# A change to a kernel

A Trainium2 kernel in raw Bass. Each change is traced through the code before it is run; then its result is given, and at the end why.

## The inputs

From the reference program:

~~~python
D_MODEL = 1024
BATCH = 1
SEQ = 512
DEPTH = 1
DEC_BATCH = 8
DEC_SEQ = 8
PAST_LEN = 4096
PAGE_SIZE = 128
HEAD_DIM = 64
N_HEADS_DIFF = 4
DIFF_V_DIM = 2 * HEAD_DIM
N_HEADS_DIL = 8
DIL_PAIRS = ((128, 1), (512, 4), (2048, 16))
WINDOW_MAX = 2048
Q_BLOCK = 128
D_FF = -(-8 * D_MODEL // (3 * 256)) * 256
ROPE_THETA = 10000.0
NORM_EPS = 1e-6
SUBLN_EPS = 1e-5
Q_A_COLS = N_HEADS_DIFF * 2 * HEAD_DIM
V_A_COLS = N_HEADS_DIFF * DIFF_V_DIM
QKV_B_COLS = N_HEADS_DIL * HEAD_DIM
QKV_COLS = 2 * Q_A_COLS + V_A_COLS + 3 * QKV_B_COLS
MIX_WIDTH = V_A_COLS + QKV_B_COLS
SPLIT_POINTS = (Q_A_COLS, 2 * Q_A_COLS, 2 * Q_A_COLS + V_A_COLS,
                2 * Q_A_COLS + V_A_COLS + QKV_B_COLS, 2 * Q_A_COLS + V_A_COLS + 2 * QKV_B_COLS)
SCALE = HEAD_DIM ** -0.5
kernel_name = "hymba_diff_dilated_decode_step"
_drawn_inputs = setup_inputs
def setup_inputs(seed: int = 0) -> dict:
    key = jax.random.key(seed)
    ks = jax.random.split(key, 24)
    f32 = jnp.float32
    n_pages = PAST_LEN // PAGE_SIZE
    n_pool = (5 * DEC_BATCH * n_pages + 3) // 4
    w_buf = min(WINDOW_MAX, PAST_LEN)
    def nrm(k, shape, scale=1.0):
        return scale * jax.random.normal(k, shape, f32)
    page_table = jax.random.permutation(ks[4], n_pool)[:DEC_BATCH * n_pages].reshape(DEC_BATCH, n_pages).astype(jnp.int32)
    return {
        "x_prompt": nrm(ks[0], (BATCH, SEQ, D_MODEL)),
        "x_sample": nrm(ks[1], (DEC_BATCH, DEC_SEQ, D_MODEL)),
        "cache_k_diff": nrm(ks[2], (DEPTH, n_pool, PAGE_SIZE, N_HEADS_DIFF, 2 * HEAD_DIM)),
        "cache_v_diff": nrm(ks[3], (DEPTH, n_pool, PAGE_SIZE, N_HEADS_DIFF, DIFF_V_DIM)),
        "page_table": page_table,
        "state_k_win": nrm(ks[5], (DEPTH, DEC_BATCH, w_buf, N_HEADS_DIL, HEAD_DIM)),
        "state_v_win": nrm(ks[6], (DEPTH, DEC_BATCH, w_buf, N_HEADS_DIL, HEAD_DIM)),
        "norm_attn_g": 1.0 + nrm(ks[7], (DEPTH, D_MODEL), 0.01),
        "w_in": nrm(ks[8], (DEPTH, D_MODEL, QKV_COLS), D_MODEL ** -0.5),
        "lambda_q1": nrm(ks[9], (DEPTH, HEAD_DIM), 0.1),
        "lambda_k1": nrm(ks[10], (DEPTH, HEAD_DIM), 0.1),
        "lambda_q2": nrm(ks[11], (DEPTH, HEAD_DIM), 0.1),
        "lambda_k2": nrm(ks[12], (DEPTH, HEAD_DIM), 0.1),
        "subln_g": 1.0 + nrm(ks[13], (DEPTH, DIFF_V_DIM), 0.01),
        "w_out": nrm(ks[14], (DEPTH, MIX_WIDTH, D_MODEL), MIX_WIDTH ** -0.5),
        "norm_ffn_g": 1.0 + nrm(ks[15], (DEPTH, D_MODEL), 0.01),
        "w_gate": nrm(ks[16], (DEPTH, D_MODEL, D_FF), D_MODEL ** -0.5),
        "w_up": nrm(ks[17], (DEPTH, D_MODEL, D_FF), D_MODEL ** -0.5),
        "w_down": nrm(ks[18], (DEPTH, D_FF, D_MODEL), D_FF ** -0.5),
        "norm_final_g": 1.0 + nrm(ks[19], (D_MODEL,), 0.01),
    }
def setup_inputs(seed=0):
    import zlib
    import numpy as np
    out = dict(_drawn_inputs(seed))
    spreads = {}
    factors = {'norm_attn_g': 5.638,
     'lambda_q1': 6.487,
     'lambda_k1': 8.0,
     'subln_g': 38.311,
     'norm_ffn_g': 32.178,
     'norm_final_g': 31.997,
     'lambda_q2': 8.0,
     'lambda_k2': 8.0}
    for name, (base, spread) in spreads.items():
        noise = np.random.default_rng([zlib.crc32(name.encode()), seed]).standard_normal(out[name].shape)
        drawn = base * np.exp(spread * noise) if base else spread * noise
        out[name] = __import__('jax').numpy.asarray(drawn.astype(out[name].dtype))
    for name, factor in factors.items():
        out[name] = (out[name] * factor).astype(out[name].dtype)
    return out
~~~

## The kernel

This version passes the check below. Parts that the changes do not touch are left out, as marked.

~~~python
import math
import numpy as np
import concourse.bass as bass
from concourse import mybir
F32 = mybir.dt.float32
F32R = mybir.dt.float32r
I32 = mybir.dt.int32
ALU = mybir.AluOpType
ACT = mybir.ActivationFunctionType
AX = mybir.AxisListType
ds = bass.ds
P = 128
D = 1024
KT = D // P
SEQ, DB, DT = 512, 8, 8
# ... lines 16 to 18 left out
NBLK = 5
ROWS = [P, P, P, P, NS]
PAST, PAGE, NPAGES, NPOOL = 4096, 128, 32, 320
WBUF, QKVB = 2048, 512
# ... lines 23 to 46 left out
def constants():
    c = np.zeros((P, C_END), np.float32)
    pos = np.concatenate([np.arange(SEQ), PAST + np.arange(NS) % DT]).astype(np.float32)
# ... lines 50 to 59 left out
    t, second, b = p % DT, p // 16 % 2, p // DT % 4
    for g in range(3):
        n = 4 if g < 2 else 2
        k, e = np.arange(32 * n) // n, np.arange(32 * n) % n
        keys = 16 * (32 * b[:, None] + k) + 4 * g + e if g < 2 else 16 * (96 + k) + 8 + 4 * e + b[:, None]
        c[:, C_LW + P * g:C_LW + P * g + 32 * n] = log_count(WBUF + t[:, None] - keys)
    same = t[:, None] == np.arange(32)[None, :] % DT
    c[:, C_SEL:C_SEL + 32] = same
    c[:, C_SEL + 32:C_SEL + 64] = np.where(same, 0, NEG)
    col = np.arange(MINI_W) - (NS - 2 * DT)
    own = (col[None, :] // DT == second[:, None]) & (col[None, :] >= 0)
    new = t[:, None] - col[None, :] % DT
    c[:, C_MINI:C_MINI + MINI_W] = np.where(own & (new >= 0), 0, NEG)
    c[:, C_MINI + MINI_W:C_MINI + 2 * MINI_W] = np.where(own, log_count(new), NEG)
    c[:, C_FLAGS] = p % 16 >= DT
# ... lines 75 to 77 left out
ITEMS = 2 * DB // 2
QUADS = [8] * 4 + [3] * 4
FIRST = [sum(QUADS[:it]) for it in range(ITEMS)]
KSLOTS = sum(QUADS)
LAG = 8
SLOTS = KSLOTS + LAG + 1
SCOLS = PAST + 2 * NS
WCOLS = WPAGES * P + NS
DENS = 2 * 9 + 4 * 9
def item_of(q):
    it = max(i for i in range(ITEMS) if FIRST[i] <= q)
    return it, q - FIRST[it]
def pages_of(q):
    it, g = item_of(q)
    return 2 if it >= 4 and g == 2 else 4
def is_last(q):
    it, g = item_of(q)
    return g == QUADS[it] - 1
def has_k(t):
    return 0 <= t < KSLOTS
def has_v(t):
# ... lines 99 to 104 stand in the diff
    return 9 * (it % 2) if it < 4 else 18 + 9 * (it - 4)
def half_of(it, g):
    return g // 4 if it < 4 else g // 2
def exps_at(t, i):
    for it in range(ITEMS):
        t0 = FIRST[it] + QUADS[it]
# ... lines 111 to 142 left out
def page_numbers():
    n, out = 0, {}
    for t in range(KSLOTS):
        for i in range(8):
            if i % 4 < pages_of(t):
# ... lines 148 to 151 left out
def x_order():
    out = []
    for t in range(SLOTS):
        for i in range(8):
# ... lines 156 to 159 left out
            if i == 6 and has_v(t - 1) and is_last(t - 1 - LAG):
                out.append(("o", item_of(t - 1 - LAG)[0]))
# ... lines 162 to 165 left out
def z_order():
    out = []
    for t in range(SLOTS):
        for i in range(8):
            if i == 4 and has_k(t) and is_last(t):
                out.append(("n", item_of(t)[0]))
# ... lines 172 to 201 left out
def ring_of(t):
    return 1 if t < KSLOTS else (t - KSLOTS) % 3
def key_load(q, i):
    return i | 1 if q >= FIRST[4] and pages_of(q) == 4 else i
def landings():
    seen, k_lands, v_lands = [[0] * 8 for ring in range(3)], {}, {}
    for q in range(KSLOTS):
        for i in range(8):
            if i % 4 < pages_of(q):
                seen[0][i] += key_load(q, i) == i
# ... lines 212 to 218 stand in the diff
    return k_lands, v_lands
K_LANDS, V_LANDS = landings()
PAIRS = FT // 2
BLOCK_OF = ((1, 0), (2, 3))
def product_no(n, j):
# ... lines 224 to 242 left out
def half_end(t, h):
    return PAGE_NO[t, 4 * h + pages_of(t) - 1] + 1
def build(nc, ins, outs):
    from contextlib import ExitStack
    ctx = ExitStack()
    with ctx:
# ... lines 249 to 253 left out
        def at(name, shape, offset, dt=F32):
            return nc.alloc_sbuf_tensor_at(name, shape, dt, offset=offset)
        ident = at("ident", [P, P], region(512))
# ... lines 257 to 273 left out
        pt_sb = at("pt_sb", [P, 16, 32], region(2048))
# ... lines 275 to 322 left out
        KR = region(16384)
        k_ring = at("k_ring", [P, 8, 512], KR)
        VR = region(16384)
        v_ring = at("v_ring", [P, 2, 4, 512], VR)
# ... lines 327 to 330 left out
        t_ring = at("t_ring", [P, 2, 4, 512], KT0)
        SB = region(4 * SCOLS)
        s_sb = at("s_sb", [P, SCOLS], SB)
# ... lines 334 to 412 left out
        ps = psum("ps", 8)
# ... lines 414 to 416 left out
        S = ps[:, 2, :]
        Z = [ps[:, 3, :], ps[:, 6, :]]
        X, Y, O = ps[:, 4, :], ps[:, 5, :], ps[:, 7, :]
# ... lines 420 to 436 left out
        x_full, x_free, y_full, y_free = sem("x_full"), sem("x_free"), sem("y_full"), sem("y_free")
# ... lines 438 to 441 left out
        k_landed = [sem(f"k_landed{i}") for i in range(8)]
        v_landed = [sem(f"v_landed{i}") for i in range(8)]
        t_landed = [sem(f"t_landed{i}") for i in range(8)]
# ... lines 445 to 451 left out
        pv_half = [sem("pv_half0"), sem("pv_half1")]
# ... lines 453 to 486 left out
        sk = ins["state_k_win"].rearrange("l b (p i) h d -> (l b) p i (h d)", i=16)
        sv = ins["state_v_win"].rearrange("l b (p i) h d -> (l b) p i (h d)", i=16)
        C_OUT, C_DOWN, C_ALL = 24, 32, 32 + 16
        N_CONST = 8
        def norm_bank(u, blk, q):
            if u < NBLK:
                return (tr_ps[:, q], main_ps[:, q], main_ps[:, 2 + q])[blk % 3]
            return (main_ps[:, q], main_ps[:, 2 + q], tr_ps[:, q])[blk % 2 if blk < 4 else 2]
# ... lines 495 to 506 stand in the diff
            return state[b, :, 4 * g + k, :] if pages_of(q) == 4 else state[b, 96:P, 8 + 4 * k:12 + 4 * k, :]
        def raw_count(n, par):
            return n * 8 + (16 - 8 * par)
        def state_pair(state, q, i):
            it, g = item_of(q)
# ... lines 512 to 514 left out
        def _(sp):
# ... lines 516 to 523 left out
            COPIES = 4
            rows = (WBUF - DT) // COPIES
            def shift_window(name, b, q):
                src = ins["state_" + name].rearrange("l b r h d -> (l b) r (h d)")
                dst = outs[name + "_sample"].rearrange("l b r h d -> (l b) r (h d)")
                sp.dma_start(dst[ds(b, 1), q * rows:(q + 1) * rows, :], src[ds(b, 1), DT + q * rows:DT + (q + 1) * rows, :])\
# ... lines 530 to 532 left out
            def load_x(blk):
                src = x_rows[:, blk, :] if blk < 4 else ins["x_sample"].rearrange("b t d -> (b t) d")
                sp.dma_start(x[0:ROWS[blk], blk, :], src).then_inc(x_in[blk], 16)
            for blk in range(NBLK):
                load_x(blk)
                if blk == 0:
                    sp.dma_start(g_rows[:, :], ins["norm_attn_g"].partition_broadcast(P)).then_inc(norm_in[0], 16)
                    sp.dma_start(ident[:, :], consts[:, C_ID:C_ID + P]).then_inc(norm_in[0], 16)
# ... lines 541 to 555 left out
            def c_chunk(n, j, cols, src):
# ... lines 557 to 559 left out
                sp.dma_start(c_raw[:, j, 0:cols * P].rearrange("p (k c) -> p k c", c=P), src).then_inc(w_landed[j], 16)
            ids = {}
            def load_page(keys, q, i):
                it, g = item_of(q)
                h, k = divmod(i, 4)
                n = pages_of(q)
                if it < 4:
                    if k == 0 and g % 2 == 0:
                        first = (2 * it + h) * NPAGES + 4 * g
                        ids[keys, h] = nc.values_load_multi_w_load_instructions(
# ... lines 570 to 577 stand in the diff
                    elif it >= 4:
                        src = state_pair(sk, q, i)
# ... lines 580 to 587 stand in the diff
                        last, h = t - 1, i // 4
                        sp.wait_ge(kt_done, PAGE_NO[last, i] + 1 if i % 4 < pages_of(last) else half_end(last, h))
                    load_page(True, t, i)
            def load_values(t, h):
                if t == KSLOTS:
                    sp.wait_ge(kt_done, half_end(KSLOTS - 1, h))
                elif t == KSLOTS + 1:
                    sp.wait_ge(pv_half[h], t - LAG - 1)
                elif t == KSLOTS + 2:
                    sp.wait_ge(scored if h else half_scored, KSLOTS)
# ... lines 598 to 606 stand in the diff
            def store_k(n):
                T = tile_of(n)
                sp.wait_ge(y_free, Y_NO["t", n] + 1)
                name = "k_diff_prompt" if T < 4 else "k_win_prompt"
                dst = outs[name].rearrange("l o (b p) h d -> p (l o b) (h d)", p=P)
                sp.dma_start(dst[:, :, (T % 4) * P:(T % 4 + 1) * P], k_stage[:, n % 2, :, :]).then_inc(k_stored[n % 2], 16)
            def store_group(g):
                s, keys = g // 2, g % 2 == 0
                sp.wait_ge(y_free, Y_NO["g", g] + 1)
                name, src, done = ("k", ks[:, :], ks_stored) if keys else ("v", v_s[:, s, :], v_stored)
                if s == 0:
                    sp.dma_start(outs[name + "_diff_sample"].rearrange("l b t h d -> (l b t) (h d)"), src).then_inc(done, 16)
                else:
                    dst = outs[name + "_win_sample"].rearrange("l b t h d -> (l b) t (h d)")
                    for b in range(DB):
                        sp.dma_start(dst[b, WBUF - DT:WBUF, :], src[b * DT:(b + 1) * DT, :]).then_inc(done, 16)
                if not keys:
                    dst = outs["v_diff_prompt" if s == 0 else "v_win_prompt"]
                    sp.dma_start(dst.rearrange("l o (b p) h d -> p (l o b) (h d)", p=P),
                                 v_tok[:, :, 512 * s:512 * s + 512]).then_inc(done, 16)
            def load_w_out(half, k):
                sp.dma_start(wo_sb[:, half, k:k + 2, :], w_out[:, k:k + 2, 512 * half:512 * half + 512]).then_inc(wo_in, 16)
# ... lines 629 to 664 left out
            load_values(LAG, 0)
            load_values(LAG, 1)
            for i in range(4):
                load_keys(1, i)
            for t in range(SLOTS):
                for i in range(8):
# ... lines 671 to 676 left out
                    if i == 0 and has_v(t - 1) and t < KSLOTS:
                        load_values(t, 1)
                    if i == 6 and has_v(t) and t + 1 < KSLOTS:
                        load_values(t + 1, 0)
                    if (t, i) == (KSLOTS - 1, 1):
                        load_values(KSLOTS, 0)
                    if (t, i) == (KSLOTS - 1, 4):
                        load_values(KSLOTS + 2, 0)
                        load_values(KSLOTS, 1)
                    if (t, i) == (KSLOTS - 1, 6):
                        load_values(KSLOTS + 1, 0)
                    if (t, i) == (KSLOTS, 0):
                        load_values(KSLOTS + 2, 1)
                        load_values(KSLOTS + 1, 1)
                    if i == 6 and t >= KSLOTS and has_v(t + 3):
                        load_values(t + 3, 0)
                        if not has_v(t + 4):
                            load_pair(1, 1, 0, w_up, True)
                    if (t, i) == (KSLOTS + 1, 1):
                        sp.wait_ge(e_t, KT)
                        load_pair(0, 0, 0, w_gate, True)
            sp.wait_ge(pv_items, ITEMS)
            load_x(4)
            def load_both(i, name, b):
# ... lines 701 to 786 left out
        def _(pe):
            def norm_transposes(u, blk):
# ... lines 789 to 794 left out
                for kt in range(KT):
                    src = xn if u < NBLK else xn2
# ... lines 797 to 817 left out
            def turn_tokens(n):
                T = tile_of(n)
                if kind_of(n) == 1:
                    pe.wait_ge(rope_done, rope_no(n + 1))
                    src = kT[:, T, :]
                else:
                    pe.wait_ge(feat_copied, 2 * n + 2)
                    src = feat[:, n % 2, 0:SEQ]
# ... lines 826 to 830 left out
            def turn_group(g):
                s, keys = g // 2, g % 2 == 0
# ... lines 833 to 837 left out
                for f in range(4):
                    src = (k_s if keys else vT_s)[:, 4 * s + f, :]
# ... lines 840 to 885 left out
            def turn_head(g):
# ... lines 887 to 890 left out
                pe.wait_ge(x_free, X_NO["h", g])
# ... lines 892 to 894 left out
            def main(p):
# ... lines 896 to 920 left out
                else:
                    e = p - ATTN
                    u, half = divmod(e, 2)
# ... lines 924 to 933 left out
            def out_tile(m, kk):
# ... lines 935 to 940 left out
                for k in (2 * kk, 2 * kk + 1):
                    w = slice(k * P, k * P + P)
                    if m == 0:
                        pe.wait_ge(x_free, X_NO["h", k] + 1)
# ... lines 945 to 950 left out
            def turn_back_prompt(m):
# ... lines 952 to 956 left out
                for blk in range(4):
                    last = nc.tensor.transpose(Y[:, blk * P:(blk + 1) * P], y_prompt[:, m % 2, blk * P:(blk + 1) * P],
                                               ident[:, :])
# ... lines 960 to 970 left out
            def score_keys(t, h):
                it, g = item_of(t)
                n = pages_of(t)
# ... lines 974 to 984 left out
                                                kt_sb[:, 4 * h:4 * h + n, c:c + 32], start=r % 2 == 0, stop=r % 2 == 1)
                last.then_inc(scored if h else half_scored, 1)
            def turn_probs(t):
                it, g = item_of(t - LAG)
                n = pages_of(t - LAG)
# ... lines 990 to 998 stand in the diff
                pe.wait_ge(exp_done, EXP_NO[it, 8] + 1)
                pe.wait_ge(x_free, X_NO["m", t])
                nc.tensor.transpose(X[0:NS, 0:P], s_sb[:, mini0(it):mini0(it) + NS], ident[:, :]).then_inc(x_full, 1)
# ... lines 1002 to 1019 stand in the diff
            def weigh_new_values(t):
                it = item_of(t - LAG)[0]
                s = it // 4
                pe.wait_ge(x_free, X_NO["m", t] + 1)
                pe.wait_ge(y_free, Y_NO["g", 2 * s + 1] + 1)
                for h in range(2):
                    for f in range(4):
                        last = nc.tensor.matmul(O[32 * f:32 * f + 32, P * h:P * h + P], ptm[:, 32 * f:32 * f + 32],
                                                v_s[:, s, f * P:(f + 1) * P], start=False, stop=True, skip_group_check=True)
                last.then_inc(pv_items, 1)
            def sample_out(k0):
                for k in range(k0, k0 + 4):
                    for h in range(2):
                        last = nc.tensor.matmul(Z[1][NS * h:NS * h + NS, :], oT_s[:, k, :], wo_sb[:, h, k, :],
# ... lines 1034 to 1039 left out
            def multiply(n, par, j):
# ... lines 1041 to 1049 left out
                elif j == 4:
                    pe.wait_ge(u2_kept, n + 1)
                elif j == 5:
                    pe.wait_ge(p7_kept, n + 1)
                elif j == 6:
# ... lines 1055 to 1061 left out
            def turn_output(it):
                pe.wait_ge(o_scaled, it + 1)
                pe.wait_ge(x_free, X_NO["o", it])
                nc.tensor.transpose(X[:, 0:P], o_row[:, :], ident[:, :]).then_inc(x_full, 1)
# ... lines 1066 to 1072 left out
            for t in range(SLOTS):
                for i in range(8):
                    if i == 4 and has_v(t):
                        turn_probs(t)
                    if i == 4 and has_k(t) and is_last(t):
                        score_new_keys(item_of(t)[0])
                    if i == 6 and has_v(t) and is_last(t - LAG):
# ... lines 1080 to 1120 left out
            def tok_transposes(src, m_done):
                for blk in range(NBLK):
                    r = ROWS[blk]
                    dst = tr_ps[0:r, 0, blk * P:(blk + 1) * P] if blk < 4 else tr_ps[0:r, 1, 0:P]
# ... lines 1125 to 1136 left out
            pe.wait_ge(x_free, len(X_NO))
# ... lines 1138 to 1187 left out
        def _(act):
# ... lines 1189 to 1204 left out
            def split_hi(n):
# ... lines 1206 to 1208 left out
                nc.scalar.activation(w_hi[:, n % 2, :], w_raw[:, n % 3, :], ACT.Copy).then_inc(w_hi_done, 1)
            def copy_tile(n, c):
# ... lines 1211 to 1216 left out
                if c and kind_of(n) == 2:
                    nc.scalar.activation(vT_s[:, tile_of(n), :], M[1][:, SEQ - HALF:HALF], ACT.Copy).then_inc(vs_saved, 1)
                nc.scalar.activation(feat[:, n % 2, c * HALF:(c + 1) * HALF], M[c][:, 0:HALF], ACT.Copy).then_inc(feat_copied, 1)
# ... lines 1220 to 1228 left out
            def evac_tokens(n):
                T = tile_of(n)
                act.wait_ge(y_full, Y_NO["t", n] + 1)
                src = Y.rearrange("p (b c) -> p b c", b=4)
                if kind_of(n) == 1:
                    if T >= 2:
                        act.wait_ge(k_stored[n % 2], 16 * (T // 2))
                    dst = k_stage[:, n % 2, :, :]
                else:
                    dst = v_tok[:, 0:4, T * P:(T + 1) * P]
                nc.scalar.activation(dst, src, ACT.Copy).then_inc(y_free, 1)
            def evac_group(g):
# ... lines 1241 to 1243 left out
                dst = ks[:, :] if g % 2 == 0 else v_s[:, g // 2, :]
                nc.scalar.activation(dst, Y[0:NS, :], ACT.Copy).then_inc(y_free, 1)
# ... lines 1246 to 1253 left out
            def evac_weights(u, c):
# ... lines 1255 to 1258 left out
                nc.scalar.activation(probT[:, u % 2, c, 0:n], Z[c][:, 0:n], ACT.Copy).then_inc(z_free[c], 1)
            def evac_out(T):
                act.wait_ge(pv_done, 4 * T + 4)
                nc.scalar.activation(oT[:, T, :], Y, ACT.Copy).then_inc(y_free, 1)
            def main(p):
# ... lines 1264 to 1281 left out
                elif p >= NORM:
# ... lines 1283 to 1294 left out
                    if r == 12:
                        act.wait_ge(hhi_done, 2 * (NBLK + 3))
                        for kh in range(2):
                            k = slice(4 * kh, 4 * kh + 4)
                            nc.scalar.activation(b1_h[:, k, :], h2[:, k, 0:HALF], ACT.Copy).then_inc(b1_high, 1)
# ... lines 1300 to 1307 left out
                else:
# ... lines 1309 to 1311 left out
                    u, half = divmod(e, 2)
# ... lines 1313 to 1339 left out
            def mix(g):
                act.wait_ge(scores_done, 4 * g + 4)
                act.wait_ge(x_full, X_NO["h", g] + 1)
                nc.scalar.activation(mix_h[:, g, :], X, ACT.Copy, scale=g_sub8 if g < 4 else 1.0).then_inc(mix_hi, 1)
            def out_split_hi(n):
# ... lines 1345 to 1348 left out
                elif n == 25:
                    act.wait_ge(masked, UNITS)
                nc.scalar.activation(o_hi[n % 2][:, :].rearrange("p (k c) -> p k c", c=P),
                                     wo_sb[:, m // 4, :, m % 4 * P:m % 4 * P + P], ACT.Copy).then_inc(w_hi_done, 1)
            def copy_out(m):
# ... lines 1354 to 1356 left out
                nc.scalar.activation(y_prompt[:, m % 2, :], M[m % 2], ACT.Copy).then_inc(e_copied, 1)
            def fetch_q(it):
                if it == 0:
                    act.wait_ge(q_zero, 2)
                else:
                    act.wait_ge(z_full[1], Z_NO["n", it - 1] + 1)
                    act.wait_ge(scored, FIRST[it])
                act.wait_ge(rope_s_done, 4 if it < 4 else rope_no(16))
                t0, col = 4 * (it // 4), 2 * DT * (it % 4)
                src = q_s[:, t0:t0 + 4, col:col + 2 * DT].rearrange("p f (h t) -> p h f t", h=2)
                for b in range(4):
                    for r in range(4 if it else 2):
                        nc.scalar.activation(q_st[32 * b:32 * b + 32, :, :, r, DT * b:DT * b + DT], src[32 * r:32 * r + 32],
                                             ACT.Copy)
                nat = q_nat[:, :, :].rearrange("p f (h c t) -> p h c f t", h=2, c=2)
                for c in range(2):
                    s = slice(64 * c, 64 * c + 64)
                    last = nc.scalar.activation(nat[s, :, c], src[s], ACT.Copy)
                last.then_inc(q_ready, 1)
            def evac_probs(t):
                q = t - LAG
# ... lines 1378 to 1389 stand in the diff
                if it:
                    act.wait_ge(pv_items, it)
                nc.scalar.activation(ptm[:, :], X[0:NS, 0:P], ACT.Copy).then_inc(x_free, 1)
            def exps(it, c):
                act.wait_ge(bias_done, it + 1)
                if 2 <= it < 4:
                    act.wait_ge(den_sum, it - 1)
                half, k = divmod(c, 4)
                if c == 8:
                    part, bias = s_sb[:, mini0(it):mini0(it) + NS], new_bias[:, it:it + 1]
# ... lines 1400 to 1406 stand in the diff
                        part = s_sb[:, at0:at0 + 512 * n].rearrange("p (g m) -> p g m", m=512)[:, :, P * k:P * k + P]
                nc.scalar.activation(part, part, ACT.Exp, scale=SCALE, bias=bias,
                                     accum_out=s_den[:, den0(it) + c:den0(it) + c + 1]).then_inc(exp_done, 1)
            def high_a(n, par):
                act.wait_ge(raw_in[par], raw_count(n, par))
                nc.scalar.activation(a_h[:, :, :], g_raw[:, par, :, 0:P], ACT.Copy).then_inc(form_high, 1)
            def high_s2(n):
                act.wait_ge(form_sum, sum_no(n, "S2"))
                nc.scalar.activation(s2_h[:, :, :], s2_t[:, :, :], ACT.Copy).then_inc(form_high, 1)
            def high_s3(n):
                act.wait_ge(form_sum, sum_no(n, "S3"))
                nc.scalar.activation(s3_h[:, :, :], s3_t[:, :, :], ACT.Copy).then_inc(form_high, 1)
            def high_s1(n):
                act.wait_ge(form_sum, sum_no(n, "S1"))
                nc.scalar.activation(s1_h[:, :, :], s1_t[:, :, :], ACT.Copy).then_inc(form_high, 1)
            def high_a22(n, par):
                act.wait_ge(raw_in[par], raw_count(n, par))
                nc.scalar.activation(a22_h[:, :, :], lhs(par, 1, 1), ACT.Copy).then_inc(form_high, 1)
            def high_s4(n):
                act.wait_ge(form_sum, sum_no(n, "S4"))
                nc.scalar.activation(s4_h[:, :, :], s2_t[:, :, :], ACT.Copy).then_inc(form_high, 1)
            PROMPT, SAMPLES = slice(0, SEQ - HALF), slice(SEQ - HALF, HALF)
            def high_t(t, form, cols):
                act.wait_ge(t_sum, t_sum_no(form, cols is SAMPLES))
                nc.scalar.activation(t[0][:, :, cols], t[2][:, :, cols], ACT.Copy).then_inc(t_high, 1)
            def high_b22(cols):
                act.wait_ge(hhi_done, 4 * NBLK if cols is SAMPLES else 2 * (NBLK + 4))
                nc.scalar.activation(b22[0][:, :, cols], h2[:, 4:8, HALF + cols.start:HALF + cols.stop], ACT.Copy)\
                    .then_inc(t_high, 1)
            def keep(n, par, j, dst, done):
                act.wait_ge(prod_done, product_no(n, j))
                nc.scalar.activation(dst[:, par, :], ps[:, BANKS[par][2 if j == 3 else 0], 0:HALF], ACT.Copy).then_inc(done, 1)
            def c_split_hi(n, j, half, width):
                act.wait_ge(w_landed[j], half * 16 - 240)
                act.wait_ge(w_used, n - 1)
                act.wait_ge(w_lo_done, n - 1)
                nc.scalar.activation(c_hi[j][:, 0:width], c_raw[:, j, 0:width], ACT.Copy).then_inc(w_hi_done, 1)
# ... lines 1444 to 1538 left out
            def high_act(q, j):
                act.wait_ge(prod_done, product_no(2 * PAIRS - 1, j))
                act.wait_ge(a_done, q + 1)
                nc.scalar.activation(a_hi[q][:, :, :], a[:, q, :, :], ACT.Copy).then_inc(ahi_done, 1)
# ... lines 1543 to 1564 left out
            def copy_e(e, j, chunks, first=False):
# ... lines 1566 to 1568 left out
                nc.scalar.activation(y_feat[:, j, :].rearrange("p (c n) -> p c n", c=2), main_ps[:, 2 * j:2 * j + 2, 0:HALF],
                                     ACT.Copy).then_inc(e_copied, 1)
# ... lines 1571 to 1581 left out
            def squares(cols, sums):
                for blk in range(NBLK):
# ... lines 1584 to 1588 left out
                    at0 = 2 * NBLK if sums is ss else 0
                    nc.scalar.activation(y_junk[0:r, cols], x[0:r, blk, cols], ACT.Square,
                                         accum_out=sums[0:r, at0 + blk:at0 + blk + 1]).then_inc(sumsq_done, 1)
# ... lines 1592 to 1602 left out
            for blk in (1, 3):
                nc.scalar.activation(xg_rows(blk), xg_rows(blk), ACT.Copy, scale=rstd[:, blk:blk + 1]).then_inc(y_scaled_act, 1)
        @block.vector
        def _(dve):
# ... lines 1607 to 1616 left out
            def norm_rows(u, blk):
# ... lines 1618 to 1621 left out
                dst, gain = (xn, g_rows) if u < NBLK else (xn2, g_ffn)
# ... lines 1623 to 1647 left out
            def rope(n):
                T = tile_of(n)
                dst, dst_s = (kT, k_s) if kind_of(n) else (qT, q_s)
# ... lines 1651 to 1658 left out
                V.tensor_tensor(dst[:, T, :], feat[:, n % 2, 0:SEQ], rot[:, 0:SEQ], ALU.add).then_inc(rope_done, 1)
# ... lines 1660 to 1699 left out
            def main(p):
# ... lines 1701 to 1724 left out
                elif p >= ATTN:
                    e = p - ATTN
                    u, half = divmod(e, 2)
# ... lines 1728 to 1741 left out
            def mix(g):
                dve.wait_ge(mix_hi, g + 1)
                hi = mix_h[:, g, :].bitcast(F32)
                if g < 4:
                    V.scalar_tensor_tensor(out=mix_l[:, g, :], in0=X, scalar=g_sub8, in1=hi, op0=ALU.mult, op1=ALU.subtract)\
                        .then_inc(x_free, 1)
                else:
                    V.tensor_tensor(mix_l[:, g, :], X, hi, ALU.subtract).then_inc(x_free, 1)
# ... lines 1750 to 1756 left out
            def turn_page(t, i):
                if not has_k(t) or i % 4 >= pages_of(t):
                    return
                at_load = key_load(t, i)
                dve.wait_ge(k_landed[at_load], K_LANDS[t, at_load])
                if t:
                    dve.wait_ge(scored if i >= 4 else half_scored, t)
                V.transpose(kt_sb[:, i, :], k_ring[:, i, :]).then_inc(kt_done, 1)
            def fetch_first_q():
                dve.wait_ge(q_zero, 2)
                dve.wait_ge(rope_s_done, 4)
                src = q_s[:, 0:4, 0:2 * DT].rearrange("p f (h t) -> p h f t", h=2)
                for b in range(4):
                    for r in (2, 3):
                        last = V.tensor_copy(q_st[32 * b:32 * b + 32, :, :, r, DT * b:DT * b + DT], src[32 * r:32 * r + 32])
                last.then_inc(q_ready_dve, 1)
            def keep_new_scores(t):
                it = item_of(t)[0]
                pair, s = it % 4, it // 4
                dve.wait_ge(z_full[1], Z_NO["n", it] + 1)
                if t >= LAG:
                    dve.wait_ge(x_full, X_NO["p", t] + 1)
                c = mini0(it)
                m = s * MINI_W + (NS - 2 * DT) - 2 * DT * pair
                V.tensor_tensor_reduce(out=s_sb[:, c:c + NS], in0=Z[1][:, 0:NS], in1=mini_mask[:, m:m + NS], scale=1.0,
                                       scalar=-3e38, op0=ALU.add, op1=ALU.max, accum_out=turned[:, 32:33]).then_inc(z_free[1], 1)
            def keep_scores(t):
                it, g = item_of(t)
                n = pages_of(t)
                dve.wait_ge(scored, t + 1)
                if t >= LAG:
                    dve.wait_ge(x_full, X_NO["p", t] + 1)
                if it == 4 and g == 0:
# ... lines 1790 to 1796 stand in the diff
                                                  op0=ALU.add, op1=ALU.max, accum_out=g_max[:, k, g:g + 1])
                last.then_inc(s_evac, 1)
            def blocks(a):
                return a.rearrange("p (k t) -> p k t", t=DT)
            def find_bias(it):
                dve.wait_ge(s_evac, FIRST[it] + QUADS[it])
                dve.wait_ge(z_free[1], Z_NO["n", it] + 1)
                V.tensor_reduce(top4, g_max[:, :, 0:QUADS[it]], AX.X, ALU.max).then_inc(top_step, 1)
                dve.wait_ge(top_step, 3 * it + 1)
                V.tensor_tensor(blocks(wide), top4.unsqueeze(2).to_broadcast([P, 4, DT]), blocks(sel_neg), ALU.add)\
# ... lines 1807 to 1810 left out
                V.tensor_reduce(row_max, turned, AX.X, ALU.max).then_inc(row_max_done, 1)
# ... lines 1812 to 1820 left out
                V.tensor_reduce(bias4[it % 2], blocks(spread_t), AX.X, ALU.add).then_inc(bias_done, 1)
            def sum_weights(it):
# ... lines 1823 to 1826 left out
                V.tensor_tensor(blocks(spread), den4.unsqueeze(2).to_broadcast([P, 4, DT]), blocks(sel), ALU.mult)\
# ... lines 1828 to 1831 left out
                V.tensor_reduce(s_sum, spread_t, AX.X, ALU.add).then_inc(den_step, 1)
                dve.wait_ge(den_step, 4 * it + 4)
                V.tensor_tensor(s_sum, s_sum, s_den[:, c0 + 8:c0 + 9], ALU.add).then_inc(den_sum, 1)
            def scale_output(it):
# ... lines 1836 to 1844 left out
                V.tensor_scalar(o_row[:, :], O[:, 0:P], s_fac[:, 0:1], None, ALU.mult).then_inc(o_first, 1)
                dve.wait_ge(o_first, it + 1)
                V.scalar_tensor_tensor(out=o_row[:, :], in0=O[:, P:2 * P], scalar=s_fac[:, 1:2], in1=o_row[:, :],
                                       op0=ALU.mult, op1=ALU.add).then_inc(o_scaled, 1)
            def write_output(it):
                dve.wait_ge(x_full, X_NO["o", it] + 1)
                V.tensor_copy(o_row[:, :], X[:, 0:P]).then_inc(x_free, 1)
                dve.wait_ge(x_free, X_NO["o", it] + 1)
# ... lines 1853 to 1875 left out
            def low(n, form, dst, src, high):
                dve.wait_ge(form_high, form_no(HIGHS, n, form))
                V.tensor_tensor(dst[:, :, :], src, high[:, :, :].bitcast(F32), ALU.subtract).then_inc(form_low, 1)
# ... lines 1879 to 1917 left out
            V.tensor_reduce(lam_sum, lam_prod[:, :, :], AX.X, ALU.add).then_inc(lam_step, 1)
# ... lines 1919 to 1932 left out
            for t in range(SLOTS):
                for i in range(8):
# ... lines 1935 to 1949 left out
                    if (t, i) == (KSLOTS + 7, 1):
                        dve.wait_ge(pv_half[1], KSLOTS - 2)
                        dve.wait_ge(hhi_done, 2 * (NBLK + 4))
                        sum_t3(PROMPT)
                    if (t, i) == (KSLOTS + 7, 3):
                        dve.wait_ge(pv_half[1], KSLOTS - 1)
# ... lines 1956 to 2134 left out
def kernel(**inputs):
# ... lines 2136 to 2142 left out
    for name, a in arrays.items():
        ins[name[3:]] = nc.dram_tensor(name, a.shape, mybir.dt.from_np(a.dtype), kind="ExternalInput").ap()
    for name, shape in _OUTS:
        outs[name] = nc.dram_tensor(f"out_{name}", shape, F32, kind="ExternalOutput").ap()
# ... lines 2147 to 2149 left out
~~~

## The check

Each version is built for the chip and then run in the instruction-level simulator with its race detector on. The run must end, and the outputs must be finite and agree with the reference within bounds. A version can fail by a data race, a semaphore race, a deadlock, NaN or inf, wrong values, a read of memory that it has not written, or a refusal by the build. The simulator fills memory that was never written with NaN and refuses most reads of bytes that still belong to an earlier tile.

## Change 1, to the kernel above

~~~diff
--- before.py
+++ after.py
@@ -99,6 +99,9 @@
     return 0 <= t - LAG < KSLOTS
 def col0(it, g):
     return 512 * g + (0 if it < 4 else WCOLS * ((it - 4) % 3))
+def part0(q, k):
+    it, g = item_of(q)
+    return col0(it, g) + (P * k if pages_of(q) == 4 else 64 * (2 * (k % 2) + k // 2))
 def mini0(it):
     return PAST + NS * (it % 2) if it < 4 else col0(it, 0) + WPAGES * P
 def den0(it):
@@ -212,7 +215,7 @@
                 k_lands[q, i] = 16 * seen[0][i]
     for q in range(KSLOTS):
         for i in range(8):
-            if i % 4 < pages_of(q):
+            if i < 2 or pages_of(q) == 4:
                 here = seen[ring_of(q + LAG)]
                 here[i] += 1
                 v_lands[q, i] = 16 * here[i]
@@ -495,12 +498,20 @@
         block = ctx.enter_context(nc.Block())
         def place_values(queue, q, i, src):
             h, k = divmod(i, 4)
-            n = pages_of(q)
-            if n == 4:
-                src = src.rearrange("(b j) c -> j b c", b=4)
-            rows, ring = slice(k, 32 * n, n), ring_of(q + LAG)
+            rows, ring = slice(k, P, 4), ring_of(q + LAG)
             dst = (k_ring[rows, 4 * h:4 * h + 4, :], v_ring[rows, h, :, :], t_ring[rows, h, :, :])[ring]
-            queue.dma_start(dst, src).then_inc((k_landed, v_landed, t_landed)[ring][i], 16)
+            queue.dma_start(dst, src.rearrange("(b j) c -> j b c", b=4))\
+                .then_inc((k_landed, v_landed, t_landed)[ring][i], 16)
+        def place_state(queue, q, h, x):
+            it, g = item_of(q)
+            b, ring = 2 * (it - 4) + h, ring_of(q + LAG)
+            if pages_of(q) == 4:
+                dst = (k_ring[:, 4 * h + x, :], v_ring[:, h, x, :], t_ring[:, h, x, :])[ring]
+                queue.dma_start(dst, sv[b, 32 * x:32 * x + 32, 4 * g:4 * g + 4, :])\
+                    .then_inc((k_landed, v_landed, t_landed)[ring][4 * h + x], 16)
+            else:
+                src = sv[b:b + 2, 96:P, 8 + 4 * x:12 + 4 * x, :].rearrange("h j b c -> h j (b c)")
+                queue.dma_start(v_ring[x:P:2, 0, :, :].rearrange("p b c -> p (b c)"), src, max_dma_last_dim=None).then_inc(v_landed[x], 16)
         def state_rows(state, q, i):
             it, g = item_of(q)
             b, k = 2 * (it - 4) + i // 4, i % 4
@@ -570,8 +581,8 @@
                             page_ids[0:1, first:first + 8], engines=[sp.engine], min_val=0, max_val=NPOOL - 1,
                             skip_runtime_bounds_check_because="page_table holds numbers of pages in the pool")[1]
                     src = (ck if keys else cv)[ds(ids[keys, h][4 * (g % 2) + k], 1)].squeeze(0)
-                else:
-                    src = state_rows(sk if keys else sv, q, i)
+                elif keys:
+                    src = state_rows(sk, q, i)
                 if keys:
                     if n == 2:
                         src = src.rearrange("p j c -> j p c")
@@ -580,8 +591,10 @@
                     at_first = i - (it >= 4 and n == 4)
                     sp.dma_start(k_ring[:, at_first:i + 1, :].squeeze(1) if at_first == i else k_ring[:, at_first:i + 1, :], src)\
                         .then_inc(k_landed[i], 16)
+                elif it < 4:
+                    place_values(sp, q, i, src)
                 else:
-                    place_values(sp, q, i, src)
+                    place_state(sp, q, h, k)
             def load_keys(t, i):
                 if has_k(t) and i % 4 < pages_of(t) and key_load(t, i) == i:
                     if t:
@@ -598,9 +611,10 @@
                 elif t > KSLOTS + 2:
                     sp.wait_ge(pv_half[h], t - LAG - 2)
                 elif t > LAG:
-                    sp.wait_ge(pv_half[h], t - LAG)
-                for k in range(pages_of(t - LAG)):
-                    load_page(False, t - LAG, 4 * h + k)
+                    sp.wait_ge(pv_half[1 if pages_of(t - LAG - 1) == 2 else h], t - LAG)
+                if h == 0 or pages_of(t - LAG) == 4:
+                    for k in range(pages_of(t - LAG)):
+                        load_page(False, t - LAG, 4 * h + k)
             sp.wait_ge(const_in, 16 * N_CONST)
             for i in range(8):
                 load_keys(0, i)
@@ -990,9 +1004,9 @@
                 pe.wait_ge(exp_done, EXP_NO[it, 4 * half_of(it, g) + 3] + 1)
                 if X_NO["p", t]:
                     pe.wait_ge(x_free, X_NO["p", t])
-                for k in range(4):
-                    c = col0(it, g) + 32 * n * k
-                    last = nc.tensor.transpose(X[0:32 * n, k * P:(k + 1) * P], s_sb[:, c:c + 32 * n], ident[:, :])
+                for k in range(n):
+                    c = col0(it, g) + P * k
+                    last = nc.tensor.transpose(X[:, k * P:(k + 1) * P], s_sb[:, c:c + P], ident[:, :])
                 last.then_inc(x_full, 1)
             def turn_new_probs(t):
                 it = item_of(t - LAG)[0]
@@ -1002,18 +1016,25 @@
             def weigh_values(t, h):
                 q = t - LAG
                 it, g = item_of(q)
-                rows = 32 * pages_of(q)
+                n = pages_of(q)
+                rows, at = (slice(0, P), h) if n == 4 else (slice(64 * h, 64 * h + 64), 0)
                 pe.wait_ge(x_free, X_NO["p", t] + 1)
                 if g == 0 and h == 0 and it:
                     pe.wait_ge(o_scaled, it)
                 ring = ring_of(t)
                 landed = (k_landed, v_landed, t_landed)[ring]
-                for k in range(pages_of(q)):
-                    pe.wait_ge(landed[4 * h + k], V_LANDS[q, 4 * h + k])
+                if n == 2 and h == 1:
+                    pe.wait_ge(pv_half[0], q + 1)
+                by_place = it >= 4 and n == 4
+                if not by_place:
+                    for k in range(n):
+                        pe.wait_ge(landed[4 * at + k], V_LANDS[q, 4 * at + k])
                 for b in range(4):
-                    values = (k_ring[0:rows, 4 * h + b, :], v_ring[0:rows, h, b, :], t_ring[0:rows, h, b, :])[ring]
+                    if by_place:
+                        pe.wait_ge(landed[4 * h + b], V_LANDS[q, 4 * h + b])
+                    values = (k_ring[rows, 4 * at + b, :], v_ring[rows, at, b, :], t_ring[rows, at, b, :])[ring]
                     for f in range(4):
-                        last = nc.tensor.matmul(O[32 * f:32 * f + 32, P * h:P * h + P], pt_sb[0:rows, 4 * f + b, :],
+                        last = nc.tensor.matmul(O[32 * f:32 * f + 32, P * h:P * h + P], pt_sb[rows, 4 * f + b, :],
                                                 values[:, f * P:(f + 1) * P],
                                                 start=g == 0 and b == 0 and h == 0, stop=False, skip_group_check=True)
                 last.then_inc(pv_half[h], 1)
@@ -1378,12 +1399,19 @@
                 act.wait_ge(x_full, X_NO["p", t] + 1)
                 if q:
                     act.wait_ge(pv_half[1], q)
-                r = slice(0, 32 * pages_of(q))
-                nc.scalar.activation(pt_sb[r].rearrange("p m (k t) -> p k m t", k=4),
-                                     X[r].rearrange("p (k m t) -> p k m t", k=4, t=DT), ACT.Copy).then_inc(x_free, 1)
+                into = pt_sb[:].rearrange("p m (k t) -> p k m t", k=4)
+                if pages_of(q) == 4:
+                    last = nc.scalar.activation(into, X.rearrange("p (k m t) -> p k m t", k=4, t=DT), ACT.Copy)
+                else:
+                    for h in range(2):
+                        r = slice(64 * h, 64 * h + 64)
+                        last = nc.scalar.activation(into[r, 2 * h:2 * h + 2],
+                                                    X[r, 0:2 * P].rearrange("p (k m t) -> p k m t", k=2, t=DT), ACT.Copy)
+                last.then_inc(x_free, 1)
                 if t > KSLOTS and has_v(t + 2):
-                    for k in range(pages_of(q + 2)):
-                        place_values(act, q + 2, 4 + k, state_rows(sv, q + 2, 4 + k))
+                    if pages_of(q + 2) == 4:
+                        for b in range(4):
+                            place_state(act, q + 2, 1, b)
             def evac_new_probs(t):
                 it = item_of(t - LAG)[0]
                 act.wait_ge(x_full, X_NO["m", t] + 1)
@@ -1400,7 +1428,7 @@
                 else:
                     bias = bias4[it % 2][:, k:k + 1]
                     if it >= 4 and half:
-                        at0 = col0(it, 2) + 64 * k
+                        at0 = part0(FIRST[it] + 2, k)
                         part = s_sb[:, at0:at0 + 64]
                     else:
                         at0, n = col0(it, 4 * half), 4 if it < 4 else 2
@@ -1790,7 +1818,7 @@
                     dve.wait_ge(lw_in, 16)
                 mask = lw[:, P * g:P * g + 32 * n] if it >= 4 else zero.to_broadcast([P, 32 * n])
                 for k in range(4):
-                    c = col0(it, g) + 32 * n * k
+                    c = part0(t, k)
                     last = V.tensor_tensor_reduce(out=s_sb[:, c:c + 32 * n].rearrange("p (j x) -> p j x", x=n),
                                                   in0=S[:, 32 * n * k:32 * n * (k + 1)].rearrange("p (x j) -> p j x", x=n),
                                                   in1=mask.rearrange("p (j x) -> p j x", x=n), scale=1.0, scalar=-3e38,
~~~

### Trace

1. Hunks in order.
 - `part0` is new: the `s_sb` column of quarter k, with a permuted order for 2-page quads.
 - `landings`: a 2-page quad counts only i = 0, 1.
 - `place_values` keeps only the 4-page form. `place_state` is new and writes k_ring, v_ring or t_ring, or for 2-page quads v_ring half 0.
 - `load_page`: state values go to `place_state`.
 - `load_values`: the `t > LAG` wait changes, and h = 1 of a 2-page quad loads nothing.
 - `turn_probs`: n transposes of 128 columns into X.
 - `weigh_values`: rows 64h..64h+63 of half 0 for 2-page quads, a new `pv_half[0]` wait, and waits per block.
 - `evac_probs`: two copies into pt_sb for 2-page quads, and no ACT load for them.
 - `exps` and `keep_scores` use `part0`.

2. Slot numbers. `QUADS` gives FIRST = 0, 8, 16, 24, 32, 35, 38, 41, with KSLOTS = 44 and SLOTS = 53. The 2-page quads are q = 34, 37, 40, 43, weighed at t = 42, 45, 48, 51. `ring_of` gives 1 for t = 42, then (45-44)%3 = 1, (48-44)%3 = 1, (51-44)%3 = 1. The hardcoded `v_ring` and `v_landed[x]` in `place_state` therefore match the ring for all four.

3. Does `part0` agree among its users? For n = 2, k = 0, 1, 2, 3 go to offsets 0, 128, 64, 192. `keep_scores` writes 64 columns at each, and `exps` reads 64 at the same `part0(FIRST[it] + 2, k)`. The span of 256 columns from 1024 equals the old four-by-64 span. With k = 2h + c, transposed block c holds batch h on partitions 64h..64h+63. For 4-page quads `part0` is `col0 + 128k`, the old value. Closed.

4. Does `evac_probs` put these where the matmul wants them? For h = 1 it writes `into[64:128, 2:4]` from X[64:128, 0:256], so k = 2 + c. Entries of the other batch, such as k = 2, 3 on partitions 0..63, keep finite values of the earlier quad. They feed only the output rows whose batch differs from column half h. Those rows already mixed the wrong batch's probabilities, and `scale_output` weights each half by its own `s_fac` column, whose setting is left out. Shapes are [64, 2, 16, 8] on both sides, starting at partition 0 or 64, which is legal for ScalarE. Nothing wrong is shown.

5. Value placement, 4-page state. Before: partition 4j+k, block b held p = 32b+j, i = 4g+k. Now x selects the block and the source is `sv[b, 32x:32x+32, 4g:4g+4]`, flattened onto 128 partitions as 4j+i. The bytes are the same, and the semaphore is now one per block; `by_place` waits `landed[4h + b]` before reading block b. The [32,4,512] against [128,512] pairing resembles the 2-page key load, a [4,32,512] source into [128,512]. Closed.

6. Value placement, 2-page. Row x + 2(32h + j) = 64h + 2j + x, block b, holds p = 96+j, i = 8+4x+b of batch h. The score column is 2j+x in batch h's 64. They match. Each of two DMAs adds 16 to `v_landed[0]` and `v_landed[1]`, as `landings` counts, and both halves wait on `landed[0]` and `landed[1]` because `at` is 0. Closed.

7. Is the PE order inside a 2-page quad sound? Half 1 waits `pv_half[0] >= q + 1`, so its row tile at 64 starts after the row tile at 0 has finished. That closes the same-bank hazard which the Trainium skill's PSUM page states for two different row tiles. The next pt_sb write waits `pv_half[1]`, hence both halves.

8. What frees v_ring half 0? Both halves of a 2-page quad now read it: `v_ring[rows, at, b, :]` with at = 0, rows 0..63 for h = 0 and 64..127 for h = 1. Any later load of half 0 has to follow `pv_half[1]`, not only `pv_half[0]`.
 - t = 43 (q = 35) follows q = 34, with 2 pages. The changed branch waits `pv_half[1] >= 35`, so q = 34 is wholly done. Closed.
 - t = 45 (q = 37) follows t = 43, a 4-page quad. `pv_half[0] >= 36` covers its half 0 reads, and half 1 is not written. Closed.
 - t = 48 (q = 40) takes the unchanged branch `elif t > KSLOTS + 2: sp.wait_ge(pv_half[h], t - LAG - 2)`. With h = 0 that is `pv_half[0] >= 38`. The ring's previous user is t = 45, q = 37, a 2-page quad. The wait says only that q = 37's half 0 matmuls finished.

9. Could another wait hold SP back? `load_values(48, 0)` is issued at (t, i) = (45, 6) by `if i == 6 and t >= KSLOTS and has_v(t + 3)`. At that moment q = 37's h = 1 matmuls are let go by `pe.wait_ge(pv_half[0], q + 1)`, that is, by the same value 38. They read v_ring[64:128, 0, :, :]. The two DMAs of q = 40 write `v_ring[x:P:2, 0, :, :]` for x = 0 and 1, covering all 128 partitions, 64..127 included. The printed SP waits before that point include those on `kt_done`, `scored`, `pv_half` at 36 and `e_t`; none needs `pv_half[1] >= 38`. Lines 671 to 676 are left out and show no such wait. The DMA and the PE stream run independently, so nothing shown orders the write after the read.

10. Before the change the same wait was enough, since h = 1 read v_ring half 1 and its reload waited `pv_half[1]`. The move into half 0 takes that away. t = 51 (q = 43) repeats the fault against t = 48 (q = 40): `pv_half[0] >= 41`, while q = 40's h = 1 still reads half 0. The chip's timing may leave the values right because the DMA has latency, but the accesses are unordered on any schedule.

11. Remaining places. The ACT loads of h = 1 skip 2-page quads, as half 0's load brings both batches. The added wait at t = 43 blocks SP on `pv_half[1]` at (42, 6); no printed line makes PE's half 1 of q = 34 need something SP issues afterwards, so no cycle appears.

12. Weighing. Layout, counts and row tiles agree. The write-after-read on v_ring half 0 at t = 48 and t = 51 stands, protected only by half 0's semaphore. A race detector that follows semaphore order should report it before any value is compared. The forecast is a data race.

Verdict before the run: it fails with a data race (chance of passing: 7 in 100).

### Result

The version failed with a data race.

~~~text
PsumBankConflict: PSUM bank conflict (core 0): PE WRITE(ps) and the earlier PE WRITE(ps) both use PSUM bank 7, partitions 0-31, and nothing orders them: the earlier instruction is PE instruction #4528 and engine PE is only synchronized with PE instructions through #4499. PSUM collision: two Tensor Engine matmuls from different row tiles (stationary operands at SBUF partitions 64 and 0, tiling mode 64x32) write the same PSUM bank quadrant (partitions 0-31 and 0-31) without ordering. The PE array runs different row tiles of one tiling mode concurrently; on trn2 this is NRT error 1004 (PSUM_COLLISION) at 4 or more fp32 columns per matmul and silently wrong sums at 1-2 columns.
Prior Instruction I-10267 :  PE Matmult out=[dt.float32@ps_set+3712:[[4096, 32], [1, 128]]] in=[dt.float32@v_ring_112_set+263680:[[4096, 64], [1, 128]], dt.float32@pt_sb_67_set+32864:[[512, 64], [1, 32]]] start_tensor_calc=False stop_tensor_calc=False tile_size=(64, 32) tile_position=(64, 0) 
Current Instruction I-10273 :  PE Matmult wait:S[y_free]>=20 out=[dt.float32@ps_set+3584:[[4096, 32], [1, 128]]] in=[dt.float32@v_s_96_set+512:[[1024, 64], [1, 128]], dt.float32@ptm_123_set:[[128, 64], [1, 32]]] start_tensor_calc=False stop_tensor_calc=True tile_size=(64, 32) tile_position=(0, 0) 
~~~

## Trying a fix

The earlier write, `ps_set+3712`, is bank 7 column 128: half 1 of a 2-page quad in `weigh_values`, with v_ring rows 64..127. The current write, `ps_set+3584` with `ptm` and `v_s`, is column 0 of `O` in `weigh_new_values`, on row tile 0. Changing `rows` to 64h moved half 1 to row tile 64. Its `pv_half[0]` wait orders the two halves, but nothing orders the new-value matmuls after half 1; step 7 looked only inside the quad. The repair must supply half 1's completion, `pv_half[1] >= q + 1`, before `weigh_new_values` writes `O`. Separately, moving both batches into v_ring half 0 leaves the reload at t = 48 and 51 waiting only on `pv_half[0] >= 38` and `>= 41`, as steps 8 to 10 found; it needs `pv_half[1]` where the ring's previous quad has 2 pages.

~~~diff
--- before.py
+++ after.py
@@ -610,5 +610,5 @@
                     sp.wait_ge(scored if h else half_scored, KSLOTS)
                 elif t > KSLOTS + 2:
-                    sp.wait_ge(pv_half[h], t - LAG - 2)
+                    sp.wait_ge(pv_half[1 if pages_of(t - LAG - 3) == 2 else h], t - LAG - 2)
                 elif t > LAG:
                     sp.wait_ge(pv_half[1 if pages_of(t - LAG - 1) == 2 else h], t - LAG)
@@ -1044,4 +1044,5 @@
                 pe.wait_ge(x_free, X_NO["m", t] + 1)
                 pe.wait_ge(y_free, Y_NO["g", 2 * s + 1] + 1)
+                pe.wait_ge(pv_half[1], t - LAG + 1)
                 for h in range(2):
                     for f in range(4):
~~~

The PE wait names the last half 1 matmul, already ahead of it in the PE stream, so row tile 0 starts after row tile 64 ends and no cycle arises. The SP wait orders both v_ring reloads after all reads of quads 37 and 40. Its risk is a deadlock if a left-out PE step before half 1 needs a later SP load, which seems unlikely. A fault in left-out lines could still be hidden. Chance of passing: 86 in 100.

The patched version passed the check.

The pass bears out that the added `pv_half[1]` wait in `weigh_new_values` removes the reported collision, with no deadlock; the patched version was not run on a chip. The patch cures the fault and keeps the change. Its PE wait also covers items 0 to 3, which needed none. No run tested either hunk alone; the SP hunk cannot order two PE matmuls, so the PE hunk is the one that answers the message. The forecast's "seems unlikely" on deadlock guessed at left-out PE lines.

## Why change 1 failed

The deciding rule is in the message and the Trainium skill's PSUM page: two matmuls from different row tiles of one tiling mode may not write one bank and quadrant unordered. In the kernel before the change, both halves of a 2-page quad used rows 0 to 63, the same row tile as the new-value matmuls, for which queue order is enough. A chip would be harmed: at 128 columns both sources give error 1004.

The trace in hindsight. The forecast of a data race came true by a wrong cause: steps 8 to 10 chose DMA against matmul on `v_ring`, not this collision. Step 7 met the right rule but stopped at half 0 against half 1. Step 12's "row tiles agree" is false across the step into `weigh_new_values`. Step 9's list "`pv_half` at 36" is incomplete: `load_values(47, 0)` at (44, 6) waits `pv_half[0]` at 37; still no printed wait reaches `pv_half[1]` at 38.

No printed line orders the `v_ring` reloads at t = 48 and 51 after half 1's reads, but no run reported this fault, and step 9 could not rule out a wait in lines 671 to 676 or in the left-out body of `load_pair`, which SP runs at (45, 1). Step 10's "unordered on any schedule" therefore claims more than the printed lines show. The patched version orders these reloads with `pv_half[1]` at 38 and 41.

To carry over. When a change moves a matmul's operands to another start partition, check the matmuls before and after it into the same PSUM bank and quadrant, including those in unchanged functions. Where two of them use different row tiles of one tiling mode, a semaphore wait or an explicit drain must order them.
